# A change to a kernel

A Trainium2 kernel in Tile. Each change is traced through the code before it is run; then its result is given, and at the end why.

## The inputs

From the reference program:

~~~python
D_MODEL = 1024
BATCH = 1
SEQ = 128
DEPTH = 1
DEC_BATCH = 1
DEC_SEQ = 512
PAST_LEN = 128
GRID_W = 64
D_A = 512
NH_A = 4
DH_A = D_A // NH_A
CHUNK = 128
D_B = 512
CONV_W = 31
D_FF = 2816
FFN_CONV = 3
N_MOD = 6
SPLIT_SIZES = (D_A, D_A, D_A, D_A, NH_A, NH_A, NH_A, NH_A, 2 * D_B, D_MODEL, D_MODEL)
IN_COLS = 4 * D_A + 4 * NH_A + 2 * D_B + 2 * D_MODEL
FORGET_BIAS = 3.0
EPS = 1e-6
kernel_name = "hybrid_mlstm_conformer_dit_step"
_first_inputs = setup_inputs
_narrow_inputs = setup_inputs
~~~

The reference program's inputs, by name, type and shape:

~~~text
x_prompt: float32 [1, 128, 1024]
x_sample: float32 [1, 512, 1024]
c: float32 [1, 1024]
state_C: float32 [1, 1, 2, 4, 128, 128]
state_n: float32 [1, 1, 2, 4, 128]
state_m: float32 [1, 1, 2, 4]
c_ctx: float32 [1024]
w_ada: float32 [1, 1024, 6144]
b_ada: float32 [1, 6144]
norm1_g: float32 [1, 1024]
w_in: float32 [1, 1024, 5136]
b_in: float32 [1, 5136]
mlstm_norm_g: float32 [1, 512]
w_proj_a: float32 [1, 512, 1024]
conv_dw_w: float32 [1, 31, 512]
conv_dw_b: float32 [1, 512]
conv_ln_g: float32 [1, 512]
conv_ln_b: float32 [1, 512]
w_proj_b: float32 [1, 512, 1024]
w_out: float32 [1, 1024, 1024]
norm2_g: float32 [1, 1024]
w_up: float32 [1, 1024, 5632]
ffn_dw_w: float32 [1, 3, 3, 2816]
ffn_dw_b: float32 [1, 2816]
w_down: float32 [1, 2816, 1024]
final_norm_g: float32 [1024]
~~~

## The kernel

This version passes the check below. Parts that the changes do not touch are left out, as marked.

~~~python
from contextlib import ExitStack
import numpy as np
import concourse.bass as bass
import concourse.tile as tile
from concourse import mybir
from concourse._compat import with_exitstack
F32 = mybir.dt.float32
F32R = mybir.dt.float32r
BF16 = mybir.dt.bfloat16
AF = mybir.ActivationFunctionType
ALU = mybir.AluOpType
P = 128
D = 1024
KD = D // P
NCTX = 128
NLAT = 512
T = NCTX + NLAT
TH = T // 2
NH = 4
NCH = T // P
CONV_W = 31
PADW = 15
TF = 656
# ... lines 24 to 31 left out
QS = float(P) ** -0.5
# ... lines 33 to 35 left out
for _name, _w in [("c", 16), ("b_ada", 48), ("norm1_g", 8), ("b_q", 4), ("b_k", 4), ("b_o", 4), ("b_gi", 1),
# ... lines 37 to 40 left out
    _n += _w
NCOLS = _n
NSEL = 128 + 128 + 4 + 8 + 8
NMASK = 2 * 128
# ... lines 45 to 67 stand in the diff
        b += [("pb", k, m) for k in range(4)]
    for nm in ("woA", "woB"):
        b += [(nm, k, m) for m in range(8) for k in range(KD)]
    for nm in ("upA", "upB"):
        b += [(nm, k, m) for m in (0, NF, 1) for k in range(KD)]
    b += [("up", k, NF + 1) for k in range(KD)]
    for i, (fs, ks) in enumerate(zip(UPS, DNS)):
# ... lines 75 to 77 left out
        for nm, npre in (("dn", 2),) if i == 0 else (("dnA", 3), ("dnB", 0)):
            b += [(nm, f, m) for m in range(npre) for f in ks[:-1]]
            b += [(nm, ks[-1], m) for m in range(npre)]
            b += [(nm, f, m) for m in range(npre, 8) for f in ks]
    return b
BLOCKS = _blocks()
GB = 8
# ... lines 85 to 146 stand in the diff
    ctx: ExitStack,
    tc: tile.TileContext,
    xT: bass.AP,
    cols_d: bass.AP,
# ... lines 151 to 157 left out
    cst_d: bass.AP,
    yT: bass.AP,
    ocst: bass.AP,
    om: bass.AP,
# ... lines 162 to 170 stand in the diff
    wp = ctx.enter_context(tc.tile_pool(name="wp", bufs=3))
    sm = ctx.enter_context(tc.tile_pool(name="sm", bufs=2))
    pools = {}
    def psum_pools(nmm, nps):
        if pools:
            pools["stack"].close()
        pools["stack"] = st = ExitStack()
        pools["mm"] = st.enter_context(tc.tile_pool(name=f"mm{nmm}", bufs=nmm, space=bass.MemoryType.PSUM))
        pools["ps"] = st.enter_context(tc.tile_pool(name=f"ps{nps}", bufs=nps, space=bass.MemoryType.PSUM))
    psum_pools(2, 4)
    ctx.enter_context(tc.manual_schedule())
    first = ExitStack()
    adp = first.enter_context(tc.tile_pool(name="adp", bufs=6))
    def A(shape, dt=F32, name="a"):
        return ap.tile(shape, dt, tag="A", name=name)
    def small(shape, name):
        if shape[1] >= 64:
            return A(shape, name=name)
        return sm.tile(shape, F32, tag=name, name=name)
    def mm_ps():
        return pools["mm"].tile([P, 2, 512], F32, tag="mm", name="mm")
    def ps():
        return pools["ps"].tile([P, 512], F32, tag="ps", name="ps")
    def halves(t):
        return t[:, 0:T].rearrange("p (h n) -> p h n", h=2)
# ... lines 196 to 199 left out
    ident = sel[:, 0:128]
    adasel = sel[:, 128:256]
    sel8 = sel[:, 260:268]
    def col(name, i=0):
        a = _COLS[name][0] + i
        return cols[:, a:a + 1]
    def colr(name):
        a, b = _COLS[name]
        return cols[:, a:b]
    bidx = {b: i for i, b in enumerate(BLOCKS)}
    stage = {}
    ready = {}
# ... lines 212 to 226 left out
        ready[g] = (hi, lo)
    state = {"g": -1}
    def W(b, width=P):
# ... lines 230 to 237 left out
        hi, lo = ready[g]
        return hi[:, o * P:o * P + width], lo[:, o * P:o * P + width]
    def three(out, whl, xhl, first, last):
        (wh, wl), (xh, xl) = whl, xhl
        for o, s in out:
            PE.matmul(o, lhsT=wh, rhs=xh[:, s], start=first, stop=False)
        for o, s in out:
# ... lines 245 to 251 stand in the diff
        for i, k in enumerate(ks):
            three(outs, W((mat, k, m)), xs[i], first and i == 0, last and i == len(ks) - 1)
        return pt
    def split(src, name, hi=None, lo=None):
        hi = A([P, T], F32R, name + "h") if hi is None else hi
        lo = A([P, T], F32R, name + "l") if lo is None else lo
        S.activation(hi, src, AF.Copy)
        V.tensor_sub(lo, src, hi.bitcast(F32))
        return hi, lo
    ones32 = cp.tile([P, 32], F32, name="ones32")
    V.memset(ones32, 1.0)
    epsc = cp.tile([P, 1], F32, name="epsc")
    V.memset(epsc, EPS)
    bgrp = T // 4
    def colsum_into(pc, tile_, n, first, last):
# ... lines 267 to 273 stand in the diff
            pt = ps()
            for j in range(2):
                g = 2 * h + j
# ... lines 277 to 283 stand in the diff
        S.activation(y, src, AF.Sqrt, scale=scale, bias=epsc)
        v = small([P, w], name + "v")
        V.tensor_scalar(v, src, scale, EPS, op0=ALU.mult, op1=ALU.add)
        V.reciprocal(y, y)
        t = small([P, w], name + "t")
        V.tensor_mul(t, y, y)
        V.scalar_tensor_tensor(t, t, -0.5, v, op0=ALU.mult, op1=ALU.mult)
        V.scalar_tensor_tensor(y, t, 1.5, y, op0=ALU.add, op1=ALU.mult)
        return y
# ... lines 293 to 312 left out
    V.tensor_scalar(sc_pad[:, :, 0:2], th.rearrange("p (k c) -> p k c", c=2), 0.5, None, op0=ALU.mult)
    mods = cp.tile([P, 48, 2], F32, name="mods")
    sc1p = cp.tile([P, 8], F32, name="sc1p")
    V.tensor_scalar(sc1p, colr("b_ada")[:, 8:16], 1.0, None, op0=ALU.add)
    halfc = cp.tile([P, 40], F32, name="halfc")
    HC = {}
    o = 0
    for nm in ("b_ua", "b_ub", "b_o", "mlstm_g", "ln_g", "ln_b", "b_ga", "b_gb"):
        a, b = _COLS[nm]
# ... lines 322 to 329 stand in the diff
    ada1_load(2)
    load(1)
    sqrt_table()
    pc = ps()
    for j in range(KD):
        sq = A([P, T], name="sq")
        S.activation(sq, x[j], AF.Square)
        colsum_into(pc, sq, bgrp, j == 0, j == KD - 1)
    r1 = rstd(pc[:, 0:bgrp], bgrp, 1.0 / D, "rs")
# ... lines 339 to 346 left out
    hs = []
# ... lines 348 to 385 left out
    pu = [[t[:, h, 0:TH] for h in range(2)] for t in pu] + [[ps()[:, 0:TH] for h in range(2)]]
    for j in range(KD + 1):
        if j < KD:
            if j > 0:
                mrows.append(ada1(j))
                ada1_mods(j, mrows[j])
            first_h(j)
            if 0 < j < KD - 3:
                ada1_load(j + 3)
# ... lines 395 to 403 stand in the diff
            for h in range(2):
                S.activation(y[:, HALF[h]], pa[h], AF.Identity, scale=0.5, bias=hcol("b_ua", m))
        else:
            S.activation(halves(y), pa[:, :, 0:TH], AF.Identity, scale=0.5, bias=hcol("b_ua", m))
        return y
    def glu_b(m, y, pb):
        t = A([P, T], name="gt")
        if isinstance(pb, list):
            for h in range(2):
                S.activation(t[:, HALF[h]], pb[h], AF.Tanh, scale=0.5, bias=hcol("b_ub", m))
# ... lines 414 to 434 left out
    def add_conv(m, g):
        for j in [MID] + [j for j in range(CONV_W) if j != MID]:
            od.later("conv", lambda m=m, g=g, j=j: conv_tap(m, g, j), m % 2)
# ... lines 438 to 440 left out
    for m in range(1, 4):
        y = y1 if m == 1 else glu_a(m, mtile("u", m, range(KD), hs))
        pb = mtile("u", m + 4, range(KD), hs)
        add_conv(m, glu_b(m, y, pb))
    modp = cp.tile([P, 32, 2, 2], F32, name="modp")
    cb = []
    def ada_cond():
        for c in range(2):
            for i in range(2):
                t = A([P, 512], name="cb")
                Q.dma_start(t, crow_d[c:c + 1, 512 * i:512 * i + 512].to_broadcast([P, 512]))
                e = A([P, 512], name="cbt")
                S.activation(e, t, AF.Tanh, scale=0.5)
                V.scalar_tensor_tensor(t, e, 1.0, t, op0=ALU.add, op1=ALU.mult)
                V.tensor_scalar(t, t, 0.5, None, op0=ALU.mult)
                cb.append(t)
    adq = {}
    def ada_load(n):
        if n < 64:
            t, i = divmod(n, 2)
            st = sp.tile([P, 512], F32, tag="ad", name="ad", bufs=2)
            Q.dma_start(st, ada2_d[t, :, 512 * i:512 * i + 512])
            adq[n] = st
    def ada_tile(n, c):
# ... lines 465 to 468 left out
        junk = sm.tile([P, 512], BF16, tag="junk", name="junk", bufs=1)
        V.scalar_tensor_tensor(junk, st, 1.0, cb[2 * c + i], op0=ALU.mult, op1=ALU.mult,
                               accum_out=modp[:, t, i, c:c + 1])
        if c == 1:
            adq.pop(n)
            ada_load(n + 2)
    def ada_done(a, b):
# ... lines 476 to 504 stand in the diff
    for k in range(KD):
        w = W(("v", k, 0), 512)
        for c in range(NCH):
            tok = slice(c * P, (c + 1) * P)
            three([(pv[c], slice(0, 512))], (hs[k][0][:, tok], hs[k][1][:, tok]), w, k == 0, k == KD - 1)
    for c in range(NCH):
        V.tensor_tensor(va[c][:, :, 0:P], pv[c].rearrange("p (a b) -> p a b", a=NH),
                        vb.rearrange("p (a b) -> p a b", a=NH), op=ALU.add)
    pg = mtile("g", 0, range(KD), hs)
    GR = 64
    FW, BW = slice(0, 4), slice(32, 36)
    ca = cp.tile([P, NCH, P], F32, name="ca")
    ej = cp.tile([P, NCH, GR], F32, name="ej")
    decb = cp.tile([P, 8, NCH], F32, name="decb")
    ones64 = cp.tile([GR, P], F32, name="ones64")
    V.memset(ones64, 1.0)
    MR = A([P, T], F32R, name="MR")
    IR = A([P, T], F32R, name="IR")
    def gates():
# ... lines 524 to 529 left out
        S.activation(az, az, AF.Exp, scale=-1.0)
        S.activation(az, az, AF.Ln, bias=1.0)
        V.tensor_sub(lf, lf, az)
        keep = A([GR, T], name="keep")
        G.memset(keep, 1.0)
        for c in range(NCH):
            G.memset(keep[FW, c * P:c * P + 1], 0.0)
            G.memset(keep[BW, c * P + P - 1:c * P + P], 0.0)
        bc = A([GR, T], name="bc")
        G.memset(bc, 0.0)
        dd = A([GR, T], name="dd")
        G.memset(dd, 0.0)
# ... lines 542 to 548 stand in the diff
        V.tensor_sub(arow, gi, bc)
        for c in range(2, NCH):
# ... lines 551 to 557 stand in the diff
        V.tensor_tensor_scan(M[BW, P - 1::-1], dd[BW, P - 1::-1], arow[BW, P - 1::-1], 0.0,
                             op0=ALU.add, op1=ALU.max)
        V.tensor_tensor_scan(M[BW, T - 1:P - 1:-1], dd[BW, T - 1:P - 1:-1], arow[BW, T - 1:P - 1:-1], m0[BW],
                             op0=ALU.add, op1=ALU.max)
        M3 = M.rearrange("p (c l) -> p c l", l=P)
        b3 = bc.rearrange("p (c l) -> p c l", l=P)
        mp = small([GR, NCH], "mp")
        ml = small([GR, NCH], "ml")
        bl = small([GR, NCH], "bl")
        G.memset(mp, 0.0)
        G.memset(ml, 0.0)
        G.memset(bl, 0.0)
# ... lines 570 to 572 left out
        me = small([GR, NCH], "me")
        V.tensor_add(me, ml, bl)
        V.tensor_copy(mp[FW, 1:2], m0[FW])
        V.tensor_copy(mp[FW, 2:NCH], me[FW, 1:NCH - 1])
# ... lines 577 to 583 stand in the diff
        V.tensor_add(mj, bc, M)
        inter = A([GR, T], name="inter")
        V.tensor_tensor(inter.rearrange("p (c l) -> p c l", l=P), mp[:, :].unsqueeze(2).to_broadcast([GR, NCH, P]),
                        M3, op=ALU.subtract)
        S.activation(inter, inter, AF.Exp)
        dec = small([GR, NCH], "dec")
        V.tensor_sub(dec, mp, ml)
        S.activation(dec, dec, AF.Exp)
        for src, dst in ((M, MR), (inter, IR)):
            V.tensor_copy(dst[0:GR, :], src)
            V.tensor_sub(dst[GR:P, :], src, dst[0:GR, :].bitcast(F32))
# ... lines 595 to 601 stand in the diff
            PE.transpose(pt[:, P:P + GR], mj[:, c * P:(c + 1) * P], ident[0:GR, 0:GR])
# ... lines 603 to 615 stand in the diff
    Q.dma_start(mk0, mask_d)
    maskb = cp.tile([P, 2, 4, P], BF16, name="maskb")
    for d in range(2):
        V.tensor_copy(maskb[:, d], mk0[:, d * P:(d + 1) * P].unsqueeze(1).to_broadcast([P, 4, P]))
    identb = cp.tile([P, P], BF16, name="identb")
# ... lines 621 to 773 stand in the diff
            for h in range(2):
                s = slice(2 * nz * h, 2 * nz * (h + 1))
# ... lines 776 to 785 stand in the diff
                s = slice(2 * nz * h, 2 * nz * (h + 1))
                V.tensor_mul(z[m][:, s], z[m][:, s], rb[h])
            V.tensor_scalar(z[m], z[m], hcol("ln_g", m), hcol("ln_b", m), op0=ALU.mult, op1=ALU.add)
            t = A([P, TF], name="zt")
            S.activation(t, z[m], AF.Tanh)
            y = A([P, T], name="zy")
            V.scalar_tensor_tensor(y[:, 0:NCTX], t[:, 0:NCTX], 1.0, z[m][:, 0:NCTX], op0=ALU.add, op1=ALU.mult)
# ... lines 793 to 827 stand in the diff
                tag = ("g1", "m2", "m2", "g2")[n // 16]
                for c in range(2):
                    od.later(tag, lambda n=n, c=c: ada_tile(n, c))
                for n1, a, b in ((15, 0, 8), (47, 8, 24), (63, 24, 32)):
                    if n == n1:
                        od.later(tag, lambda a=a, b=b: ada_done(a, b))
        sg = [sgt.pop(("ga", m)), sgt.pop(("gb", m))]
        for i, (nm, src) in enumerate((("pa", hA), ("pb", zs))):
            pt = mtile(nm, m, range(4), src)
            V.scalar_tensor_tensor(halves(sg[i]), halves(sg[i]), 1.0, pt[:, :, 0:TH], op0=ALU.add, op1=ALU.mult)
        V.tensor_add(sg[0], sg[0], sg[1])
        if m < NA2 // 2:
            mg.append(split(sg[0], "mg", A2([P, T], F32R, "mgh"), A2([P, T], F32R, "mgl")))
        else:
            mg.append(split(sg[0], "mg"))
    PIECES = [[(0, 0, NCTX), (1, NCTX, TH)], [(1, TH, T)]]
    def mhalf(mat, m, ks, xs, h, pt=None, first=True, last=True):
        pt = mm_ps()[:, h, 0:TH] if pt is None else pt
        for i, k in enumerate(ks):
            three([(pt, HALF[h])], W((mat, k, m)), xs[i], first and i == 0, last and i == len(ks) - 1)
        return pt
    def residual(xj, pt, gate, h):
        for c, a, b in PIECES[h]:
            V.scalar_tensor_tensor(xj[:, a:b], pt[:, a - h * TH:b - h * TH], gate[:, c:c + 1], xj[:, a:b],
# ... lines 852 to 858 left out
    hgrp = TH // 4
    def norm_add(m, h, pc):
        sq = A([P, TH], name="sq2")
        S.activation(sq, x2[m][:, HALF[h]], AF.Square)
        pend.append((sq, pc, m))
    def norm_flush():
        while pend:
            sq, pc, m = pend.pop(0)
            colsum_into(pc, sq, hgrp, m == 0, m == 7)
    def bcast_half(r):
        pt = ps()
# ... lines 870 to 876 stand in the diff
    def norm2(h, pc):
        if h == 0:
            od.need("m2")
            V.tensor_scalar(a2, mods[:, 32:40, :], 1.0, None, op0=ALU.add)
            V.tensor_mul(a2, a2, colr("norm2_g").unsqueeze(2).to_broadcast([P, 8, 2]))
# ... lines 882 to 888 stand in the diff
            t = A([P, TH], name="h2")
            V.tensor_mul(t, x2[j][:, s], rb)
            for c, a, b in PIECES[h]:
                V.tensor_scalar(t[:, a - h * TH:b - h * TH], t[:, a - h * TH:b - h * TH], a2[:, j, c:c + 1],
# ... lines 893 to 899 stand in the diff
    t_n2 = []
    for h in range(2):
        pc2 = None
        for m in range(8):
            pt = mhalf(("woA", "woB")[h], m, range(KD), mg, h)
            if m == 0:
                pc2 = ps()
# ... lines 907 to 921 left out
    def ffn_gate(f, pgt):
# ... lines 923 to 926 left out
        acc = A([P, TF], name="acc")
# ... lines 928 to 956 left out
    for h in range(2):
        if h == 1:
            od.finish(t_n2[1])
        for pt, m in zip(pts, first3):
            mhalf(("upA", "upB")[h], m, range(KD), h2, h, pt=pt[:, h, 0:TH])
            if h == 1 and m == 0:
                ge0 = ffn_gate(0, pt)
            if h == 1 and m == NF:
                ffn_act(0, ge0, pt)
    ge1 = ffn_gate(1, pts[2])
    ffn_act(1, ge1, mtile("up", NF + 1, range(KD), h2))
    for f in UPS[0][2:]:
        ffn_tile(f)
    ks = DNS[0]
    pts = [mtile("dn", m, ks[:-1], [acts[f] for f in ks[:-1]], last=False) for m in range(2)]
    od.need("g2")
    for m in range(8):
        if m < 2:
            pt = mtile("dn", m, ks[-1:], [acts[ks[-1]]], pt=pts[m], first=False)
        else:
            pt = mtile("dn", m, ks, [acts[f] for f in ks])
        for h in range(2):
            residual(x2[m], pt[:, h, 0:TH], g2c[:, m, :], h)
    for f in ks:
        acts.pop(f)
    for f in UPS[1]:
        ffn_tile(f)
# ... lines 984 to 997 stand in the diff
        npre = 3 if h == 0 else 0
        pts = [mhalf(mat, m, ks[:-1], [acts[f] for f in ks[:-1]], h, last=False) for m in range(npre)]
        for m in range(8):
            if m < npre:
                pt = mhalf(mat, m, ks[-1:], [acts[ks[-1]]], h, pt=pts[m], first=False)
            else:
                pt = mhalf(mat, m, ks, [acts[f] for f in ks], h)
            if m == 0:
                pc3 = ps()
# ... lines 1007 to 1017 left out
def _layout(inputs):
# ... lines 1019 to 1026 left out
    at = 0
    for nm, w in (("q", 512), ("k", 512), ("v", 512), ("o", 512), ("if", 4), ("ff", 4), ("ib", 4), ("fb", 4),
                  ("u", 1024), ("ga", 1024), ("gb", 1024)):
# ... lines 1030 to 1038 left out
    for nm in ("q", "k", "o", "ga", "gb"):
# ... lines 1040 to 1090 left out
    for nm, key in (("wo", "w_out"), ("up", "w_up"), ("dn", "w_down")):
# ... lines 1092 to 1095 left out
    for i, (nm, k, m) in enumerate(BLOCKS):
        w[i] = mats[nm][k * P:(k + 1) * P, m * P:(m + 1) * P]
    a["w"] = np.ascontiguousarray(np.transpose(w.reshape(NGRP, GB, P, P), (0, 2, 1, 3))).reshape(NGRP, P, GB * P)
    C = f["state_C"][0, 0].reshape(8, P, P)
# ... lines 1100 to 1104 left out
def kernel(**inputs):
# ... lines 1106 to 1109 left out
    arrays, args = {}, []
    for name in _INS:
        a = np.ascontiguousarray(lay[name])
        arrays[f"in_{name}"] = a
        args.append(nc.dram_tensor(f"in_{name}", a.shape, mybir.dt.from_np(a.dtype), kind="ExternalInput").ap())
    for name, shape in _OUTS:
        args.append(nc.dram_tensor(f"out_{name}", shape, F32, kind="ExternalOutput").ap())
# ... lines 1117 to 1120 left out
    cs = np.transpose(r["out_ocst"], (1, 0, 2)).reshape(1, 1, 2, NH, P, P + 1)
# ... lines 1122 to 1129 left out
~~~

## The check

Each version is built for the chip and then run in the instruction-level simulator with its race detector on. The run must end, and the outputs must be finite and agree with the reference within bounds. A version can fail by a data race, a semaphore race, a deadlock, NaN or inf, wrong values, a read of memory that it has not written, or a refusal by the build. The simulator fills memory that was never written with NaN and refuses most reads of bytes that still belong to an earlier tile. Tile gives a tile its slot at its first write; tiles of one tag take their slots in the order in which the code first writes them, while other ready work may be reordered; a deadlock over slots is found when the kernel is built. The race detector takes semaphore waits and drains, with what follows from them, as order. Queue order serves between TensorE's matmuls and transposes, except in the row-tile case below; on another engine it does not order a compute instruction's write after an earlier compute instruction's read, whatever the distance. It also counts as data races, when nothing orders them, two engines on one PSUM bank and 32-partition quadrant, reads included; two matmuls from different row tiles of one tiling mode into one bank and quadrant; and two Pool instructions in which different Q7 cores both read or both write the same 16 partitions, the cores being counted from each operand's start partition. A wait on an engine's compute instruction covers its earlier compute instructions. Most reads of SBUF or PSUM bytes last written under another tensor's name are refused, padding included.

## Change 1, to the kernel above

~~~diff
--- before.py
+++ after.py
@@ -45,23 +45,25 @@
 UPS = [list(range(0, NFH + 1)), list(range(NFH + 1, NF))]
 DNS = [list(range(0, NFH)), list(range(NFH, NF))]
 NPRE = 2
-NPOST = 2
-NA = 48
-NA2 = 10
+NA = 38
+NA2 = 18
+NB = 19
+NC2 = 11
+SLACK = 600.0
+KQ = [("k", 0), ("k", 1), ("q", 0), ("q", 1), ("k", 2), ("k", 3), ("q", 2), ("q", 3)]
 def _blocks():
     b = []
     for k in range(KD):
         b += [("u", k, 0), ("u", k, 4), ("u", k, 1)]
     for c in (5, 2, 6, 3, 7):
         b += [("u", k, c) for k in range(KD)]
-    b += [("k", k, m) for m in range(4) for k in range(KD)]
+    b += [(nm, k, m) for nm, m in KQ[:4] for k in range(KD)]
     b += [("v", k, m) for k in range(KD) for m in range(4)]
     b += [("g", k, 0) for k in range(KD)]
-    b += [("q", k, m) for m in range(4) for k in range(KD)]
-    b += [(nm, k, m) for m in range(NPRE) for nm in ("ga", "gb") for k in range(KD)]
+    b += [(nm, k, m) for nm, m in KQ[4:] for k in range(KD)]
     b += [("o", k, m) for m in range(4) for k in range(KD)]
     for m in range(8):
-        for mm in range(NPRE, NPRE + NPOST) if m == 0 else (m + NPRE + NPOST - 1,):
+        for mm in range(NPRE) if m == 0 else (m + NPRE - 1,):
             if mm < 8:
                 b += [(nm, k, mm) for nm in ("ga", "gb") for k in range(KD)]
         b += [("pa", k, m) for k in range(4)]
@@ -85,62 +87,109 @@
 NSTART = 2 * GB
 NGRP = -(-len(BLOCKS) // GB)
 class _Timed:
-    def __init__(self, eng, clock, key):
-        self._eng, self._clock, self._key = eng, clock, key
+    def __init__(self, eng, order, key):
+        self._eng, self._order, self._key = eng, order, key
     def __getattr__(self, name):
         fn = getattr(self._eng, name)
         def call(*args, **kw):
-            out = kw.get("out", args[0] if args else None)
-            n = 1
-            for d in out.shape[1:]:
-                n *= d
-            fast = name in ("tensor_scalar", "tensor_copy", "memset")
-            self._clock.add(self._key, (125 if name == "scalar_tensor_tensor" else 75) + n / (1.92 if fast else 0.96))
+            ops = [a for a in (*args, *kw.values()) if hasattr(a, "tensor")]
+            self._order.issue(self._key, name, ops, kw)
             return fn(*args, **kw)
         return call
 class _Order:
+    LAT = 150.0
     def __init__(self):
-        self.now = 0.0
         self.free = {}
+        self.ready = {}
         self.side = []
         self.bg = {}
-    def add(self, key, ns):
-        self.free[key] = max(self.free.get(key, 0.0), self.now) + ns
+        self.line = None
+    @property
+    def now(self):
+        return self.free.get("PE", 0.0)
+    @staticmethod
+    def _size(ap):
+        n = 1
+        for d in ap.shape[1:]:
+            n *= d
+        return n
+    def cost(self, key, name, ops, kw):
+        n = self._size(ops[0])
+        if key == "PE":
+            n = self._size(ops[2])
+            if ops[2].tensor.dtype == F32:
+                if kw.get("tile_position") is not None:
+                    return n / 2.4 + 10
+                return max(4 * n / 2.4, 213.0) if n >= P else 410.0
+            return n / 2.4 + 3 if n >= 256 or ops[2].tensor.dtype == BF16 else 213.0
+        if key == "S":
+            return 95 + n / 1.2 + (93 if "accum_out" in kw else 0)
+        if key == "V":
+            fast = name in ("tensor_scalar", "tensor_copy", "memset")
+            if name == "reciprocal":
+                return 70 + 6.2 * n
+            return (125 if name == "scalar_tensor_tensor" else 75) + n / (1.92 if fast else 0.96)
+        if key == "G":
+            return 70 + n * 1.1
+        return ops[0].shape[0] * n * 4 / 360.0
+    def issue(self, key, name, ops, kw):
+        out, ins = ops[0], ops[1:]
+        acc = kw.get("accum_out")
+        t = max([self.free.get(key, 0.0)] + [self.ready.get(a.tensor.name, 0.0) for a in ins if a is not acc])
+        if key == "Q":
+            t = max(t, self.now)
+        if key == "PE" and not kw.get("start", True):
+            pass
+        elif key in ("V", "S", "G"):
+            t = max(t, self.ready.get(out.tensor.name, 0.0) - self.LAT)
+        t += self.cost(key, name, ops, kw)
+        self.free[key] = t
+        done = t + (2000.0 if key == "Q" else self.LAT)
+        for a in (out,) if acc is None else (out, acc):
+            self.ready[a.tensor.name] = done
+        if self.line is not None and key != "PE":
+            self.line[0] = max(self.line[0], done)
     def spawn(self, gen):
-        t = [self.now, gen, False]
+        t = [0.0, gen, False]
         self.side.append(t)
         self._go(t)
         return t
     def _go(self, t):
+        outer, self.line = self.line, t
+        t[0] = self.now
         try:
-            t[0] = self.now + 1000.0 * (next(t[1]) or 0.0)
+            t[0] += 1000.0 * (next(t[1]) or 0.0)
         except StopIteration:
             t[2] = True
             self.side.remove(t)
-    def step(self, ns):
-        self.now += ns
+        self.line = outer
+    def step(self):
         for t in list(self.side):
             if not t[2] and t[0] <= self.now:
                 self._go(t)
-        while self.bg and self.free.get("V", 0.0) < self.now + 600.0:
+        while self.bg and self.free.get("V", 0.0) < self.now + SLACK:
             self.fill()
     def finish(self, *tasks):
         for t in tasks:
             while not t[2]:
-                self.now = max(self.now, t[0])
-                self.step(0.0)
-                if not t[2] and t[0] <= self.now:
-                    self._go(t)
+                first = min((s for s in self.side), key=lambda s: s[0])
+                self.free["PE"] = max(self.now, first[0])
+                self._go(first)
+                self.step()
     def later(self, tag, fn, lane=0):
         self.bg.setdefault(lane, []).append((tag, fn))
     def fill(self):
+        outer, self.line = self.line, None
         lane = next(iter(self.bg))
         work = self.bg.pop(lane)
         work.pop(0)[1]()
         if work:
             self.bg[lane] = work
+        self.line = outer
+    def waits(self, tag):
+        return any(t == tag for work in self.bg.values() for t, _ in work)
     def need(self, tag):
-        while any(t == tag for work in self.bg.values() for t, _ in work):
+        while self.waits(tag):
             self.fill()
 @with_exitstack
 def tile_trunk(
@@ -162,9 +211,8 @@
 ):
     nc = tc.nc
     od = _Order()
-    V = _Timed(nc.vector, od, "V")
-    S, G, PE = nc.scalar, nc.gpsimd, nc.tensor
-    Q = nc.sync
+    V, S, G, PE, Q = (_Timed(e, od, k) for e, k in ((nc.vector, "V"), (nc.scalar, "S"), (nc.gpsimd, "G"),
+                                                    (nc.tensor, "PE"), (nc.sync, "Q")))
     cp = ctx.enter_context(tc.tile_pool(name="cp", bufs=1))
     ap = ctx.enter_context(tc.tile_pool(name="ap", bufs=NA))
     sp = ctx.enter_context(tc.tile_pool(name="sp", bufs=3))
@@ -245,7 +293,7 @@
             PE.matmul(o, lhsT=wh, rhs=xl[:, s], start=False, stop=False)
         for o, s in out:
             PE.matmul(o, lhsT=wl, rhs=xh[:, s], start=False, stop=last)
-        od.step(3 * sum((s.stop - s.start) for _, s in out) / 2.4)
+        od.step()
     def mtile(mat, m, ks, xs, pt=None, first=True, last=True):
         pt = mm_ps() if pt is None else pt
         outs = [(pt[:, h, 0:TH], HALF[h]) for h in range(2)]
@@ -267,7 +315,6 @@
         for g in range(4):
             PE.matmul(pc[32 * g:32 * g + 32, 0:n], lhsT=ones32, rhs=tile_[:, g * n:(g + 1) * n],
                       start=first, stop=last, tile_position=(0, 32 * g))
-        od.now += n / 0.6
     def bcast(r, n):
         out = []
         for h in range(2):
@@ -277,7 +324,6 @@
                 PE.matmul(pt[:, j * n:(j + 1) * n], lhsT=sel[:, 256 + g:257 + g].to_broadcast([P, P]), rhs=r,
                           start=True, stop=True)
             out.append(pt[:, 0:2 * n])
-        od.now += 4 * n / 0.6
         return out
     def rstd(src, w, scale, name):
         y = small([P, w], name + "y")
@@ -322,8 +368,6 @@
         V.tensor_scalar(halfc[:, o:o + b - a], cols[:, a:b], 0.5, None, op0=ALU.mult)
         HC[nm] = o
         o += b - a
-    bqs = cp.tile([P, 4], F32, name="bqs")
-    V.tensor_scalar(bqs, colr("b_q"), QS, None, op0=ALU.mult)
     ada1_load(0)
     ada1_load(1)
     load(0)
@@ -395,9 +439,6 @@
         if j >= 1:
             u0_k(j - 1)
     first.close()
-    ap2 = ctx.enter_context(tc.tile_pool(name="ap2", bufs=NA2))
-    def A2(shape, dt=F32, name="b"):
-        return ap2.tile(shape, dt, tag="B", name=name)
     def glu_a(m, pa):
         y = A([P, T], name="gy")
         if isinstance(pa, list):
@@ -476,29 +517,35 @@
         V.tensor_add(mods[:, 16 + a:16 + b, :], modp[:, a:b, 0, :], modp[:, a:b, 1, :])
         V.tensor_add(mods[:, 16 + a:16 + b, :], mods[:, 16 + a:16 + b, :],
                      colr("b_ada")[:, 16 + a:16 + b].unsqueeze(2).to_broadcast([P, b - a, 2]))
+    mid = ExitStack()
+    bp = mid.enter_context(tc.tile_pool(name="bp", bufs=NB))
+    cp2 = mid.enter_context(tc.tile_pool(name="cp2", bufs=NC2))
+    P1 = P + 1
+    def B(shape, name):
+        return bp.tile(shape, F32, tag="B", name=name)
+    def C2(shape, name):
+        return cp2.tile(shape, F32, tag="C", name=name)
     kT = []
-    ktm = []
-    def k_tokens():
-        for c in range(NCH):
-            pt = ps()
-            for h in range(NH):
-                PE.transpose(pt[:, h * P:(h + 1) * P], kT[h][:, c * P:(c + 1) * P], ident)
-            od.now += 870.0
-            t = A2([P, NH, P], name="ktm")
-            S.activation(t, pt.rearrange("p (h d) -> p h d", h=NH), AF.Copy)
-            ktm.append(t)
-            yield 2.0
-    for m in range(4):
-        pt = mtile("k", m, range(KD), hs)
-        t = A([P, T], name="k")
-        S.activation(halves(t), pt[:, :, 0:TH], AF.Identity, bias=col("b_k", m))
-        kT.append(t)
-    vb = A([P, 512], name="vb")
+    qT = []
+    bqs = cp.tile([P, 4], F32, name="bqs")
+    V.tensor_scalar(bqs, colr("b_q"), QS, None, op0=ALU.mult)
+    def kq_tile(nm, m):
+        pt = mtile(nm, m, range(KD), hs)
+        t = A([P, T], name=nm)
+        if nm == "k":
+            S.activation(halves(t), pt[:, :, 0:TH], AF.Identity, bias=col("b_k", m))
+            kT.append(t)
+        else:
+            S.activation(halves(t), pt[:, :, 0:TH], AF.Identity, scale=QS, bias=bqs[:, m:m + 1])
+            qT.append(t)
+    for nm, m in KQ[:4]:
+        kq_tile(nm, m)
+    vb = B([P, 512], "vb")
     Q.dma_start(vb, vbias_d.to_broadcast([P, 512]))
     va = []
     for c in range(NCH):
-        t = A2([P, NH, P + 1], name="v")
-        G.memset(t[:, :, P:P + 1], 1.0)
+        t = B([P, NH, P1], "v")
+        G.memset(t[:, :, P:P1], 1.0)
         va.append(t)
     pv = [mm_ps(), mm_ps()]
     pv = [pv[c // 2][:, c % 2, :] for c in range(4)] + [ps()]
@@ -542,7 +589,7 @@
         M = A([GR, T], name="M")
         G.memset(M, 0.0)
         pk1 = A([P, T], name="pk1")
-        yield 1.0
+        yield
         V.tensor_tensor_scan(bc[FW, :], keep[FW, :], lf[FW, :], 0.0, op0=ALU.mult, op1=ALU.add)
         V.tensor_tensor_scan(bc[BW, ::-1], keep[BW, ::-1], lf[BW, ::-1], 0.0, op0=ALU.mult, op1=ALU.add)
         arow = pk1[0:GR, :]
@@ -551,7 +598,7 @@
             V.tensor_copy(dd[FW, c * P:c * P + 1], bc[FW, c * P - 1:c * P])
         for c in range(1, NCH - 1):
             V.tensor_copy(dd[BW, c * P + P - 1:c * P + P], bc[BW, (c + 1) * P:(c + 1) * P + 1])
-        yield 1.0
+        yield
         m0 = col("m0")
         V.tensor_tensor_scan(M[FW, 0:P], dd[FW, 0:P], arow[FW, 0:P], 0.0, op0=ALU.add, op1=ALU.max)
         V.tensor_tensor_scan(M[FW, P:T], dd[FW, P:T], arow[FW, P:T], m0[FW], op0=ALU.add, op1=ALU.max)
@@ -577,7 +624,7 @@
         V.tensor_copy(mp[BW, NCH - 1:NCH], m0[BW])
         V.tensor_copy(mp[BW, 1:NCH - 1], me[BW, 2:NCH])
         Q.dma_start(om, me[:, 0:1])
-        yield 1.0
+        yield
         V.tensor_tensor(pk1[GR:P, :].rearrange("p (c l) -> p c l", l=P), arow.rearrange("p (c l) -> p c l", l=P),
                         ml[:, :].unsqueeze(2).to_broadcast([GR, NCH, P]), op=ALU.subtract)
         mj = A([GR, T], name="mj")
@@ -595,7 +642,7 @@
         dg = small([GR, 8, NCH], "dg")
         V.tensor_tensor(dg, sel8[0:GR, :].unsqueeze(2).to_broadcast([GR, 8, NCH]),
                         dec[:, :].unsqueeze(1).to_broadcast([GR, 8, NCH]), op=ALU.mult)
-        yield 8.0
+        yield
         for c in range(NCH):
             pt = ps()
             PE.transpose(pt[:, 0:P], pk1[:, c * P:(c + 1) * P], ident)
@@ -603,13 +650,10 @@
             V.tensor_copy(ca[:, c, 0:GR], pt[:, 0:GR])
             S.activation(ca[:, c, GR:P], pt[:, GR:P], AF.Exp)
             S.activation(ej[:, c, :], pt[:, P:P + GR], AF.Exp, scale=-1.0)
-            od.now += 600.0
-            yield 0.8
+            yield
         pt = ps()
         PE.matmul(pt[:, 0:8 * NCH], lhsT=ones64, rhs=dg.rearrange("p a b -> p (a b)"), start=True, stop=True)
         V.tensor_copy(decb.rearrange("p a b -> p (a b)"), pt[:, 0:8 * NCH])
-    t_gates = od.spawn(gates())
-    t_ktm = od.spawn(k_tokens())
     Ca = cp.tile([P, 8, P + 1], F32, name="Ca")
     Q.dma_start(Ca, cst_d)
     mk0 = A([P, NMASK], name="mk0")
@@ -621,153 +665,164 @@
     V.tensor_copy(identb, ident)
     selM = cp.tile([P, 8], F32R, name="selM")
     V.tensor_copy(selM, sel[:, 268:276])
-    qT = []
-    for m in range(4):
-        pt = mtile("q", m, range(KD), hs)
-        t = A([P, T], name="q")
-        S.activation(halves(t), pt[:, :, 0:TH], AF.Identity, scale=QS, bias=bqs[:, m:m + 1])
-        qT.append(t)
-    od.finish(t_gates, t_ktm)
     hf_ = {}
     hA = []
-    sgo = []
-    P1 = P + 1
+    sgo = {}
+    PR = {}
+    def setup(p):
+        hd = (2 * p, 2 * p + 1)
+        kq, E, qp = [], [], {}
+        for c in range(NCH):
+            tok = slice(c * P, (c + 1) * P)
+            pt = ps()
+            for i, h in enumerate(hd):
+                PE.transpose(pt[:, i * P:(i + 1) * P], kT[h][:, tok], ident)
+            for i, h in enumerate(hd):
+                PE.matmul(pt[:, (2 + i) * P:(3 + i) * P], lhsT=kT[h][:, tok], rhs=qT[h][:, tok],
+                          start=True, stop=True)
+            t = B([P, 2, 2, P], "kq")
+            S.activation(t, pt.rearrange("p (a h l) -> p a h l", a=2, h=2), AF.Copy)
+            kq.append(t)
+            E.append(B([P, 2, 2, P], "E"))
+            yield
+        pe = ps()
+        for d in range(2):
+            for i, h in enumerate(hd):
+                o = pe[:, (2 * d + i) * P:(2 * d + i + 1) * P]
+                PE.matmul(o, lhsT=identb, rhs=maskb[:, d, 0, :], start=True, stop=False)
+                PE.matmul(o, lhsT=selM[:, 4 * d + h:4 * d + h + 1].to_broadcast([P, P]), rhs=MR[:, 0:P],
+                          start=False, stop=True)
+        for d in range(2):
+            for i, h in enumerate(hd):
+                S.activation(E[0][:, d, i, :], pe[:, (2 * d + i) * P:(2 * d + i + 1) * P], AF.Exp, scale=-1.0,
+                             bias=ca[:, 0, 32 * d + h:32 * d + h + 1])
+        PR[p] = (kq, E, qp)
+        yield
+        for d in range(2):
+            for i, h in enumerate(hd):
+                lhs = selM[:, 4 * d + h:4 * d + h + 1].to_broadcast([P, P])
+                pe = ps()
+                PE.matmul(pe, lhsT=identb, rhs=maskb[:, d].rearrange("p a b -> p (a b)"), start=True, stop=False)
+                PE.matmul(pe, lhsT=lhs, rhs=MR[:, P:T], start=False, stop=True)
+                for c in range(1, NCH):
+                    S.activation(E[c][:, d, i, :], pe[:, (c - 1) * P:c * P], AF.Exp, scale=-1.0,
+                                 bias=ca[:, c, 32 * d + h:32 * d + h + 1])
+                pi = ps()
+                PE.matmul(pi, lhsT=lhs, rhs=IR[:, P:T], start=True, stop=True)
+                qq = B([P, NLAT], "qp")
+                V.tensor_mul(qq, qT[h][:, P:T], pi)
+                qp[d, i] = qq
+                yield
+    def scan(p, d):
+        kq, E, qp = PR[p]
+        hd = (2 * p, 2 * p + 1)
+        order = list(range(NCH)) if d == 0 else [0] + list(range(NCH - 1, 0, -1))
+        row = 32 * d
+        def pre(c, last):
+            V.tensor_mul(E[c][:, d], kq[c][:, 1], E[c][:, d])
+            if last:
+                return None
+            kw = C2([P, 2, P], "kw")
+            for i, h in enumerate(hd):
+                V.tensor_scalar(kw[:, i, :], kq[c][:, 0, i, :], ca[:, c, GR + row + h:GR + row + h + 1], None,
+                                op0=ALU.mult)
+            return kw
+        kw = pre(order[0], False)
+        for n, c in enumerate(order):
+            last = n == NCH - 1
+            yield
+            if not last:
+                pk = ps()
+                for i, h in enumerate(hd):
+                    PE.matmul(pk[:, i * P1:(i + 1) * P1], lhsT=kw[:, i, :], rhs=va[c][:, h, :], start=True, stop=True)
+            pn = ps()
+            for i, h in enumerate(hd):
+                o = pn[:, i * P1:(i + 1) * P1]
+                if c > 0:
+                    PE.matmul(o, lhsT=qp[d, i][:, (c - 1) * P:c * P], rhs=Ca[:, 4 * d + h, :], start=True, stop=False)
+                PE.matmul(o, lhsT=E[c][:, d, i, :], rhs=va[c][:, h, :], start=(c == 0), stop=True)
+            if c == 0:
+                cs = C2([P, 2, P1], "cs")
+                V.tensor_copy(cs, pk[:, 0:2 * P1].rearrange("p (a b) -> p a b", a=2))
+                Q.dma_start(ocst[:, 4 * d + 2 * p:4 * d + 2 * p + 2, :], cs)
+            elif not last:
+                for i, h in enumerate(hd):
+                    V.scalar_tensor_tensor(Ca[:, 4 * d + h, :], Ca[:, 4 * d + h, :], decb[:, 4 * d + h, c:c + 1],
+                                           pk[:, i * P1:(i + 1) * P1], op0=ALU.mult, op1=ALU.add)
+            rd = sm.tile([P, 2], F32, tag="rd", name="rd", bufs=4)
+            den = pn[:, 0:2 * P1].rearrange("p (a b) -> p a b", a=2)[:, :, P:P1]
+            S.activation(rd.unsqueeze(2), den, AF.Abs)
+            V.tensor_max(rd, rd, ej[:, c, row + 2 * p:row + 2 * p + 2])
+            V.reciprocal(rd, rd)
+            first = (p, c) not in hf_
+            if first:
+                hf_[p, c] = C2([P, 2, P], "hf")
+            for i in range(2):
+                num = pn[:, i * P1:i * P1 + P]
+                if first:
+                    S.activation(hf_[p, c][:, i, :], num, AF.Identity, scale=rd[:, i:i + 1])
+                else:
+                    V.scalar_tensor_tensor(hf_[p, c][:, i, :], num, rd[:, i:i + 1], hf_[p, c][:, i, :],
+                                           op0=ALU.mult, op1=ALU.add)
+            if not last:
+                kw = pre(order[n + 1], n + 1 == NCH - 1)
+    def head_out(p):
+        hd = (2 * p, 2 * p + 1)
+        hA.extend((A([P, T], F32R, "hAh"), A([P, T], F32R, "hAl")) for _ in hd)
+        sa = small([P, NCH, 2], "sa")
+        sq = C2([P, 2, P], "hsq")
+        for c in range(NCH):
+            for i in range(2):
+                S.activation(sq[:, i, :], hf_[p, c][:, i, :], AF.Square, accum_out=sa[:, c, i:i + 1])
+        r = rstd(sa.rearrange("p a b -> p (a b)"), 2 * NCH, 1.0 / P, "hr")
+        while any(h not in sgo for h in hd):
+            yield
+        for c in range(NCH):
+            hh = hf_.pop((p, c))
+            for i in range(2):
+                V.tensor_scalar(hh[:, i, :], hh[:, i, :], r[:, 2 * c + i:2 * c + i + 1], None, op0=ALU.mult)
+            yield
+            pt = ps()
+            for i in range(2):
+                PE.transpose(pt[:, i * P:(i + 1) * P], hh[:, i, :], ident)
+            tok = slice(c * P, (c + 1) * P)
+            t = C2([P, 2, P], "ha")
+            for i, h in enumerate(hd):
+                V.tensor_mul(t[:, i, :], pt[:, i * P:(i + 1) * P], sgo[h][:, tok])
+            for i, h in enumerate(hd):
+                S.activation(hA[h][0][:, tok], t[:, i, :], AF.Copy)
+            for i, h in enumerate(hd):
+                V.tensor_sub(hA[h][1][:, tok], t[:, i, :], hA[h][0][:, tok].bitcast(F32))
+            yield
     def mlstm():
-        QK = []
-        for c in range(NCH):
-            pq = ps()
-            for h in range(NH):
-                PE.matmul(pq[:, h * P:(h + 1) * P], lhsT=kT[h][:, c * P:(c + 1) * P],
-                          rhs=qT[h][:, c * P:(c + 1) * P], start=True, stop=True)
-            od.now += 870.0
-            t = A([P, NH, P], name="qk")
-            S.activation(t, pq.rearrange("p (h l) -> p h l", h=NH), AF.Copy)
-            QK.append(t)
-            yield 0.8
-        qps = []
-        for i in range(8):
-            pi = ps()
-            PE.matmul(pi, lhsT=selM[:, i:i + 1].to_broadcast([P, P]), rhs=IR[:, P:T], start=True, stop=True)
-            qq = A([P, NLAT], name="qp")
-            V.tensor_mul(qq, qT[i % 4][:, P:T], pi)
-            qps.append(qq)
-            od.now += 216.0
-            yield 0.8
-        for d in range(2):
-            qp = qps[4 * d:4 * d + 4]
-            E = []
-            for h in range(NH):
-                i = 4 * d + h
-                e = A([P, T], name="E")
-                lhs = selM[:, i:i + 1].to_broadcast([P, P])
-                for a, b in ((0, P), (P, T)):
-                    pe = ps()
-                    PE.matmul(pe[:, 0:b - a], lhsT=identb,
-                              rhs=maskb[:, d].rearrange("p a b -> p (a b)")[:, 0:b - a], start=True, stop=False)
-                    PE.matmul(pe[:, 0:b - a], lhsT=lhs, rhs=MR[:, a:b], start=False, stop=True)
-                    for c in range(a // P, b // P):
-                        S.activation(e[:, c * P:(c + 1) * P], pe[:, c * P - a:(c + 1) * P - a], AF.Exp, scale=-1.0,
-                                     bias=ca[:, c, 32 * d + h:32 * d + h + 1])
-                od.now += 700.0
-                E.append(e)
-                yield 1.2
-            order = list(range(NCH)) if d == 0 else [0] + list(range(NCH - 1, 0, -1))
-            row = 32 * d
-            def pre(c):
-                for h in range(NH):
-                    V.tensor_mul(E[h][:, c * P:(c + 1) * P], QK[c][:, h, :], E[h][:, c * P:(c + 1) * P])
-                kw = A([P, NH, P], name="kw")
-                for h in range(NH):
-                    V.tensor_scalar(kw[:, h, :], ktm[c][:, h, :], ca[:, c, GR + row + h:GR + row + h + 1], None,
-                                    op0=ALU.mult)
-                return kw
-            kw = pre(order[0])
-            yield 1.0
-            for n, c in enumerate(order):
-                last = n == NCH - 1
-                if not last:
-                    pk = [ps(), ps()]
-                    for h in range(NH):
-                        PE.matmul(pk[h // 2][:, (h % 2) * P1:(h % 2 + 1) * P1], lhsT=kw[:, h, :], rhs=va[c][:, h, :],
-                                  start=True, stop=True)
-                    od.now += 870.0
-                pn = [ps(), ps()]
-                for h in range(NH):
-                    o = pn[h // 2][:, (h % 2) * P1:(h % 2 + 1) * P1]
-                    if c > 0:
-                        PE.matmul(o, lhsT=qp[h][:, (c - 1) * P:c * P], rhs=Ca[:, 4 * d + h, :], start=True, stop=False)
-                    PE.matmul(o, lhsT=E[h][:, c * P:(c + 1) * P], rhs=va[c][:, h, :], start=(c == 0), stop=True)
-                od.now += 1300.0
-                yield 0.8
-                if c == 0:
-                    cs = A([P, NH, P1], name="cs")
-                    for i in range(2):
-                        V.tensor_copy(cs[:, 2 * i:2 * i + 2, :], pk[i][:, 0:2 * P1].rearrange("p (a b) -> p a b", a=2))
-                    Q.dma_start(ocst[:, 4 * d:4 * d + 4, :], cs)
-                elif not last:
-                    for h in range(NH):
-                        V.scalar_tensor_tensor(Ca[:, 4 * d + h, :], Ca[:, 4 * d + h, :],
-                                               decb[:, 4 * d + h, c:c + 1],
-                                               pk[h // 2][:, (h % 2) * P1:(h % 2 + 1) * P1],
-                                               op0=ALU.mult, op1=ALU.add)
-                rd = small([P, NH], "rd")
-                for i in range(2):
-                    den = pn[i][:, 0:2 * P1].rearrange("p (a b) -> p a b", a=2)[:, :, P:P1]
-                    S.activation(rd[:, 2 * i:2 * i + 2].unsqueeze(2), den, AF.Abs)
-                V.tensor_max(rd, rd, ej[:, c, row:row + NH])
-                V.reciprocal(rd, rd)
-                if d == 0:
-                    hf_[c] = A([P, NH, P], name="hf")
-                for h in range(NH):
-                    num = pn[h // 2][:, (h % 2) * P1:(h % 2) * P1 + P]
-                    if d == 0:
-                        S.activation(hf_[c][:, h, :], num, AF.Identity, scale=rd[:, h:h + 1])
-                    else:
-                        V.scalar_tensor_tensor(hf_[c][:, h, :], num, rd[:, h:h + 1], hf_[c][:, h, :],
-                                               op0=ALU.mult, op1=ALU.add)
-                if not last:
-                    kw = pre(order[n + 1])
-                yield 2.5
-    def head_out():
-        hA.extend((A([P, T], F32R, "hAh"), A([P, T], F32R, "hAl")) for _ in range(NH))
-        rs = []
-        for c in range(NCH):
-            hh = hf_[c]
-            ss = sm.tile([P, NH], F32, tag="ss", name="ss", bufs=NCH)
-            sq = A([P, NH, P], name="hsq")
-            for h in range(NH):
-                S.activation(sq[:, h, :], hh[:, h, :], AF.Square, accum_out=ss[:, h:h + 1])
-            rs.append(ss)
-        sa = small([P, NCH, NH], "sa")
-        for c in range(NCH):
-            V.tensor_copy(sa[:, c, :], rs[c])
-        r = rstd(sa.rearrange("p a b -> p (a b)"), NCH * NH, 1.0 / P, "hr")
-        yield 2.0
-        for c in range(NCH):
-            hh = hf_[c]
-            for h in range(NH):
-                V.tensor_scalar(hh[:, h, :], hh[:, h, :], r[:, NH * c + h:NH * c + h + 1], None, op0=ALU.mult)
-            yield 0.6
-            pt = ps()
-            for h in range(NH):
-                PE.transpose(pt[:, h * P:(h + 1) * P], hh[:, h, :], ident)
-            od.now += 870.0
-            tok = slice(c * P, (c + 1) * P)
-            for h in range(NH):
-                t = A([P, P], name="ha")
-                V.tensor_mul(t, pt[:, h * P:(h + 1) * P], sgo[h][:, tok])
-                S.activation(hA[h][0][:, tok], t, AF.Copy)
-                V.tensor_sub(hA[h][1][:, tok], t, hA[h][0][:, tok].bitcast(F32))
-            yield 0.8
+        while not t_gates[2]:
+            yield
+        for p in range(2):
+            while len(qT) < 2 * p + 2 or len(kT) < 2 * p + 2:
+                yield
+            t = od.spawn(setup(p))
+            while not t[2]:
+                yield
+            ts_ = [od.spawn(scan(p, d)) for d in range(2)]
+            while not all(t[2] for t in ts_):
+                yield
+            t_ho.append(od.spawn(head_out(p)))
+    t_ho = []
+    t_gates = od.spawn(gates())
+    t_ml = od.spawn(mlstm())
+    for nm, m in KQ[4:]:
+        kq_tile(nm, m)
     nz = TF // 4
     zs = []
     def conv_norm():
+        while od.waits("conv"):
+            yield
         pc = ps()
         for m in range(4):
             colsum_into(pc, z[m], nz, m == 0, m == 3)
         mu = small([P, nz], "mu")
         V.tensor_scalar(mu, pc[:, 0:nz], 1.0 / 512, None, op0=ALU.mult)
-        yield 0.8
+        yield
         mb = bcast(mu, nz)
         pc = ps()
         for m in range(4):
@@ -776,10 +831,10 @@
                 V.tensor_sub(z[m][:, s], z[m][:, s], mb[h])
             sq = A([P, TF], name="zsq")
             S.activation(sq, z[m], AF.Square)
-            yield 1.5
+            yield
             colsum_into(pc, sq, nz, m == 0, m == 3)
         rz = rstd(pc[:, 0:nz], nz, 1.0 / 512, "rs")
-        yield 3.0
+        yield
         rb = bcast(rz, nz)
         for m in range(4):
             for h in range(2):
@@ -793,35 +848,34 @@
             V.scalar_tensor_tensor(y[:, NCTX:T], t[:, NCTX + PADW:T + PADW], 1.0, z[m][:, NCTX + PADW:T + PADW],
                                    op0=ALU.add, op1=ALU.mult)
             zs.append(split(y, "z"))
-            yield 1.0
+            yield
     sgt = {}
     def gate_tile(nm, m):
         pt = mtile(nm, m, range(KD), hs)
         t = A([P, T], name=nm)
         S.activation(halves(t), pt[:, :, 0:TH], AF.Tanh, scale=0.5, bias=hcol("b_" + nm, m))
         sgt[nm, m] = t
-    t_ml = od.spawn(mlstm())
-    for m in range(NPRE):
-        for nm in ("ga", "gb"):
-            gate_tile(nm, m)
     for m in range(4):
         pt = mtile("o", m, range(KD), hs)
         t = A([P, T], name="sgo")
         S.activation(halves(t), pt[:, :, 0:TH], AF.Tanh, scale=0.5, bias=hcol("b_o", m))
         V.tensor_scalar(t, t, 1.0, hcol("mlstm_g", m), op0=ALU.add, op1=ALU.mult)
-        sgo.append(t)
-    od.finish(t_ml)
-    od.need("conv")
-    t_ho = od.spawn(head_out())
+        sgo[m] = t
     t_cn = od.spawn(conv_norm())
     mg = []
+    ap2 = None
+    def A2(shape, dt=F32, name="b"):
+        return ap2.tile(shape, dt, tag="B", name=name)
     for m in range(8):
-        for mm in range(NPRE, NPRE + NPOST) if m == 0 else (m + NPRE + NPOST - 1,):
+        for mm in range(NPRE) if m == 0 else (m + NPRE - 1,):
             if mm < 8:
                 gate_tile("ga", mm)
                 gate_tile("gb", mm)
         if m == 0:
-            od.finish(t_ho, t_cn)
+            od.finish(t_ml)
+            od.finish(t_cn, *t_ho)
+            mid.close()
+            ap2 = ctx.enter_context(tc.tile_pool(name="ap2", bufs=NA2))
             psum_pools(3, 2)
             ada_cond()
             for n in range(64):
@@ -870,7 +924,6 @@
         for g in range(4):
             PE.matmul(pt[:, g * hgrp:(g + 1) * hgrp], lhsT=sel[:, 256 + g:257 + g].to_broadcast([P, P]), rhs=r,
                       start=True, stop=True)
-        od.now += 4 * hgrp / 0.6
         return pt[:, 0:TH]
     a2 = cp.tile([P, 8, 2], F32, name="a2")
     h2 = []
@@ -882,7 +935,7 @@
             for j in range(KD):
                 h2.append((A([P, T], F32R, "h2h"), A([P, T], F32R, "h2l")))
         r2 = rstd(pc[:, 0:hgrp], hgrp, 1.0 / D, "rs")
-        yield 3.0
+        yield
         rb = bcast_half(r2)
         s = HALF[h]
         for j in range(KD):
@@ -893,7 +946,7 @@
                                 mods[:, 24 + j, c:c + 1], op0=ALU.mult, op1=ALU.add)
             S.activation(h2[j][0][:, s], t, AF.Copy)
             V.tensor_sub(h2[j][1][:, s], t, h2[j][0][:, s].bitcast(F32))
-            yield 0.5
+            yield
     od.need("g1")
     g1h = cp.tile([P, 8, 2], F32, name="g1h")
     V.tensor_scalar(g1h, mods[:, 16:24, :], 0.5, None, op0=ALU.mult)
@@ -984,14 +1037,14 @@
     ks = DNS[1]
     def final(h, pc):
         r3 = rstd(pc[:, 0:hgrp], hgrp, 1.0 / D, "rs")
-        yield 3.0
+        yield
         rb = bcast_half(r3)
         s = HALF[h]
         for j in range(KD):
             V.scalar_tensor_tensor(x2[j][:, s], x2[j][:, s], col("final_g", j), rb, op0=ALU.mult, op1=ALU.mult)
             Q.dma_start(yT[j, :, s], x2[j][:, s])
             if h == 0:
-                yield 0.5
+                yield
     for h in range(2):
         mat = ("dnA", "dnB")[h]
         pc3 = None
~~~

### Trace

1. The hunks, in order.
 - Constants: `NA` 48→38, `NA2` 10→18, new `NB = 19`, `NC2 = 11`, `SLACK`, `KQ`. `NPOST` goes, and `_blocks` follows `KQ` and the new gate order.
 - `_Timed`/`_Order`: all five engines are wrapped, and a cost model keeps the clock. It decides only where side generators are spliced into the code order.
 - `three`, `colsum_into`, `bcast`, `bcast_half`: hand clock updates go.
 - `A2` moves. New pools `bp` (tag "B") and `cp2` (tag "C") sit on the stack `mid`, and `bqs` moves down.
 - `kq_tile` replaces the k and q loops; `vb` and `va` move to `bp`.
 - `gates`: yields lose their numbers.
 - mLSTM: rewritten per head pair as `setup`, `scan`, `head_out`, `mlstm`.
 - `conv_norm` waits on `od.waits("conv")`. The output loop finishes the tasks, closes `mid`, opens `ap2`.
 - `norm2`, `final`: bare yields.

2. Weight order. `_blocks` now gives k0, k1, q0, q1, v, g, k2, k3, q2, q3, o, then for m = 0 the gates 0 and 1, and for m ≥ 1 gate m + 1. The code calls `kq_tile` on `KQ[:4]`, v, g, `KQ[4:]`, o, and gates `range(NPRE)` or `m + NPRE - 1`. Both follow the same sequence, and side tasks call no `W`. Closed by `for nm, m in KQ[4:]`.

3. `setup` and `scan` data. `pt` columns 0–255 hold two transposed k tiles and 256–511 hold two QK products; the rearrange `"p (a h l)"` puts k at a = 0 and QK at a = 1. `pre` multiplies `kq[c][:, 1]` into `E[c][:, d]` and takes `kq[c][:, 0, i, :]` for `kw`. Head index 2p + i matches `Ca[:, 4 * d + h, :]`, and `ej[:, c, row + 2 * p:row + 2 * p + 2]` matches `rd` of two columns. Is any E part read unwritten? All of `E[0]` is written in the first pair of loops, and chunks 1–4 for every d and i before `scan` is spawned. Closed by `while not t[2]` after `od.spawn(setup(p))`.

4. PSUM accumulation. In `pn`, head 0's two-matmul group ends before head 1's begins, with disjoint columns 0–128 and 129–257. The Trainium skill's PSUM page says a first matmul clears the bits of the bank, not its data, so head 0's finished sums survive. The four groups of `pe` likewise run one after another. Two columns of 129 fp32 are 1032 bytes, within one 2 KiB bank. Closes.

5. Pool "B", 19 slots. `vb` 1, `v` 5, then kq 5, E 5, qp 4 for p = 0, which is 20. `vb` is last read in the `va` adds, long before the last `qp`, so 19 live tiles fit. Pair 1 starts after both scans of pair 0 are issued, so their 14 slots return. Closes exactly.

6. Pool "C", 11 slots. If `head_out(0)` still waits for `sgo`, five hf of pair 0 are live. Scans of pair 1 in alternation then reach ten hf plus two kw at d = 1, n = 2: 12 against 11. Is that reached? `sgo[0]` and `sgo[1]` come after six mtiles following the spawn, each 8 × 6 matmuls of 136 ns, about 6.5 µs, so near 39 µs. `gates`, `setup(0)`, five dependent scan steps and `setup(1)` must pass before that point. It probably comes later; possible but not shown.

7. Space. Old: 48 × 2624 + 10 × 2560 = 151,552 bytes. New with `mid`: 38 × 2624 = 99,712, plus 19 × 2080 = 39,520, plus 11 × 1056 = 11,616, total 150,848. With `ap2`: 99,712 + 18 × 2560 = 145,792. Both are lower. Closes.

8. Pool "A", 38 slots, at m = 0 after the two `od.finish` calls. Which tiles still have readers in later code?
 - `hs`: eight (hi, lo) pairs, read by `gate_tile` until the gate with mm = 7. 16 tiles.
 - `sgt`: ga0, gb0, ga1, gb1. 4 tiles.
 - `hA`: `A([P, T], F32R, "hAh"), A([P, T], F32R, "hAl")` for four heads, read by "pa" up to m = 7. 8 tiles.
 - `zs`: `split(y, "z")` defaults to `A`, read by "pb" up to m = 7. 8 tiles.
 That is 36. The allocation of `hs` is in left-out lines. Space argues that it is in A: 151,552 bytes of old A and A2, plus sixteen tiles of 2560 (40,960), is 192,512. Three buffers of hi and lo weights of 1024 fp32 columns (24,576, if each has them) make 217,088, above the about 208 KiB that the Trainium skill's SBUF page calls usable. So `hs` outside A would hardly have fitted the passing version.

9. `ada_cond()` then runs four trips, each with `t = A([P, 512], name="cb")`, kept in `cb`, and `e = A([P, 512], name="cbt")`. Trip 1: t1 is 37, e1 is 38. Trip 2: e1 is freed by `V.scalar_tensor_tensor(t, e, 1.0, t, ...)`, so t2 takes slot 38. Then e2 needs a 39th slot. The cb tiles are read by `ada_tile` work queued later, so t1 and t2 stay. What could free one? The first release is ga0 or gb0, in the combine after "pa" and "pb" of m = 0. On VectorE that follows the multiply that needs e2. Under `tc.manual_schedule()` with code order on the queue, the release sits behind the waiter. The old count here was 16 + 8 + 8 + 8 + 4 + 1 = 45 of 48, so it fitted.

10. Could reordering on VectorE rescue it? Suppose the m = 0 and m = 1 combines slipped ahead of the cb work; `mg` now goes wholly to `A2`, as 8 < 18 // 2. Without that slip, look at m = 1: hs 16, cb 4, hA 8, zs 8, ga1 and gb1 make 38. The gates ga2 and gb2 want slots 39 and 40. Their matmuls hold two of the three `mm` buffers, "pa" of m = 1 takes the third, and "pb" follows when "pa" is evacuated. That might still let `tensor_add` free one tile if the queues ran independently, but only if step 9 was passed. So the demand of 40–41 exceeds 38 at two places, and only broad reordering escapes.

11. Remaining places. `finish` takes `min` over `self.side`, and a waiting task keeps its place there. `mlstm` bare waits get their time from `now`, which `finish` raises to the earliest task, so a spinning task can alternate with others. `conv_norm` waits for "conv", and `self.step()` drains background work only while VectorE's modelled time is under `now + SLACK`. The Python loops end once PE time catches up. Pool closing: `mid.close()` follows the last `head_out`, so no B or C tile is used later. FFN slot use lies in left-out lines.

12. Weighing. The arithmetic, indices, PSUM and the B pool close. The "A" pool is the fault met first: 36 long-lived tiles, plus four kept cb tiles and a temporary, against 38 slots. The C pool is a second, schedule-dependent risk of the same class. The doubt is the unseen allocation of `hs`. Expected: the build finds a deadlock over the slots of tag "A" around `ada_cond`.

Verdict before the run: it deadlocks (chance of passing: 33 in 100).

### Result

The version deadlocked.

~~~text
DeadlockException: Deadlock detected!
Tile cbt_3183 (needed by I-3184, InstActivation from kernel.py::97) is waiting for a slot of tag 'A' of pool 'ap' (bufs=38); all of that tag's slots are held by cb_3175, cb_3181, ga_2841, ga_2978, gb_2916, gb_3058, hAh_2058, hAh_2060, hAh_2552, hAh_2554, hAl_2059, hAl_2061, hAl_2553, hAl_2555, hh_239, hh_262, hh_319, hh_364, hh_415, hh_460, hh_501, hh_552, hl_240, hl_263, hl_320, hl_365, hl_416, hl_461, hl_502, hl_553, zh_3122, zh_3134, zh_3146, zh_3158, zl_3123, zl_3135, zl_3147, zl_3159.
If the tiles on a line above must be live at the same time, raise bufs= for their tag or give some of them another tag.
  line 1170, in kernel: with tile.TileContext(nc) as tc:
~~~

## Trying a fix

Steps 8 and 9 found it: the message's 38 holders of `ap` (bufs=38) are the 36 counted tiles, cb_3175 and cb_3181; cbt_3183 is e2. Step 10's shortage at m = 1 goes too once cb and cbt leave tag A for `ap2`, with the last `mg` pair in A.

~~~diff
--- before.py
+++ after.py
@@ -489,7 +489,7 @@
         for c in range(2):
             for i in range(2):
-                t = A([P, 512], name="cb")
+                t = A2([P, 512], name="cb")
                 Q.dma_start(t, crow_d[c:c + 1, 512 * i:512 * i + 512].to_broadcast([P, 512]))
-                e = A([P, 512], name="cbt")
+                e = A2([P, 512], name="cbt")
                 S.activation(e, t, AF.Tanh, scale=0.5)
                 V.scalar_tensor_tensor(t, e, 1.0, t, op0=ALU.add, op1=ALU.mult)
@@ -891,5 +891,5 @@
             V.scalar_tensor_tensor(halves(sg[i]), halves(sg[i]), 1.0, pt[:, :, 0:TH], op0=ALU.add, op1=ALU.mult)
         V.tensor_add(sg[0], sg[0], sg[1])
-        if m < NA2 // 2:
+        if m < NA2 // 2 - 2:
             mg.append(split(sg[0], "mg", A2([P, T], F32R, "mgh"), A2([P, T], F32R, "mgl")))
         else:
~~~

After the two `od.finish` calls, tag A then peaks at 36 for m = 0 and m = 1. `ap2` holds four cb tiles plus seven `mg` pairs, 18 of 18; the cbt tiles are released earlier. The eighth pair enters A after `hs` is gone. No pool grows. The risk is the FFN: left-out lines likely place activations in A or `ap2`, and cb tiles live until the last `ada_tile`, so a second slot shortage could appear there. Chance of passing: 70 in 100.

The patched version deadlocked.

~~~text
DeadlockException: Deadlock detected!
Tile ah_6538 (needed by I-6540, InstActivation from kernel.py::97) is waiting for a slot of tag 'B' of pool 'ap2' (bufs=18); all of that tag's slots are held by ah_5646, ah_5752, ah_5883, ah_6014, ah_6145, ah_6276, ah_6407, al_5647, al_5753, al_5884, al_6015, al_6146, al_6277, al_6408, cb_3175, cb_3181, cb_3187, cb_3193.
Tile wst_6618 (needed by I-6619, InstDMACopy from kernel.py::97) is waiting for a slot of tag 'st' of pool 'sp' (bufs=3); all of that tag's slots are held by wst_6416, wst_6487, wst_6547.
If the tiles on a line above must be live at the same time, raise bufs= for their tag or give some of them another tag.
  line 1170, in kernel: with tile.TileContext(nc) as tc:
~~~

### A second try, on top of the first

The first fault is gone: no line names tag A, and `ada_cond` got through. The patch fell short, because it moved the four kept cb tiles into a pool that left-out FFN code also uses. The first line's 18 holders of `ap2` are seven ah, seven al and four cb; ah_6538, likely the eighth tile's activation, finds no slot. The cb tiles are freed only after the last `ada_tile` of tag g2, queued with `od.later`. `fill` may leave that work until `od.need("g2")`, which stands after `for f in UPS[0][2:]:`, so its readers lie behind the blocked activation. The second line, wst_6618 against `sp` (bufs=3), is likely the weight load stalled behind the same wait. The repair must issue the cb readers before that loop; seven pairs fit beside cb, and only two tiles come earlier.

~~~diff
--- before.py
+++ after.py
@@ -1019,4 +1019,5 @@
     ge1 = ffn_gate(1, pts[2])
     ffn_act(1, ge1, mtile("up", NF + 1, range(KD), h2))
+    od.need("g2")
     for f in UPS[0][2:]:
         ffn_tile(f)
~~~

All cb readers are then issued while at most two activation pairs sit in `ap2`, so four slots return and nine pairs can fit. The later `od.need("g2")` finds nothing queued. The two `ad` buffers are released by the same VectorE sequence, so draining early adds no cycle, and no space is added. What remains is whether the left-out rule sends at most nine pairs to `ap2` and leaves the rest of the FFN within 38 slots of A. Chance of passing: 71 in 100.

The patched version passed the check.

The run confirms the two patches together, not on a chip; neither the cbt move nor the lowered `mg` bound was tested alone. They cure both shortages and keep the change. "freed only after the last `ada_tile`" is loose: two cb tiles end at n = 62. "must issue the cb readers before that loop" is too strict: by the same count, any place before the eighth activation is early enough. The early drain gives up spreading leftover g2 work over the first `ffn_tile` calls. The later `od.need("g2")` is now redundant. That ah belongs to the FFN, and how many of its pairs go to `ap2`, rests on left-out lines; the run shows only that they fit.

## Why change 1 failed

Tiles of one tag share its `bufs` slots, and a slot returns only after its tile's last use, read or write. If every holder's last reader has to run behind the waiter, as the combine and the `ada_tile` work do here on VectorE's queue, nothing can let go. Before the change 48 slots covered the 45 tiles needed at this point; after it 41 are needed there, and `NA = 38` gives three fewer.

The second fault follows the same rule in `ap2`. Work queued with `od.later` has no place in the code order until `fill` issues it, so its readers may come after another allocation in the pool. Where the pool has no slots to spare, they must be able to run without the instruction that waits for a slot; issuing them, as `od.need` does here, before the allocation that needs the slots is the plain way.

On a chip. The build stops while the instructions are being ordered, so no program exists and nothing reaches a chip.

The trace in hindsight. The verdict was right. Steps 8 and 9 decided it. Step 8 rested on the left-out allocation of `hs`, inferred from space; the names in the first message settle it.

Step 11 is right that "a spinning task can alternate with others", but not for its reason. In `t[0] += 1000.0 * (next(t[1]) or 0.0)` Python reads `t[0]` before `next` runs, so what `issue` writes to `self.line[0]` is overwritten and a bare yield leaves `t[0]` at the `now` of its start. No sibling is then timed later than `now`, `finish` raises nothing, and its `self.step()` runs every task. Its "The Python loops end once PE time catches up" is unsupported: if only a waiting `conv_norm` is left, nothing in `finish` advances PE time. The build got past both `finish` calls, so that case did not arise. Step 1's "It decides only where side generators are spliced" does not hold either: with the printed yields, all bare, each `step` runs every side task, and what the clock decides there is when background work is filled, by VectorE's modelled time. Step 6's microseconds therefore do not place the splices. That work mattered in the second fault, in the FFN whose slot use step 11 left open.

Step 6's C-pool doubt is settled: all eight hA tiles held slots at the first stop, and the patched version keeps `NC2 = 11`. Step 10's second shortage at m = 1 was not reached in the failing version; with cb in `A2` the patched version needs 36 there.

To carry over. When a change cuts `bufs` of a shared tag or adds tiles to it, list every tile of that tag still awaiting a reader at each later allocation, temporaries included. Where they exceed the slots, check that some holder's last reader can run without the waiter; a reader that the code writes earlier is the plain case. Before moving tiles to another pool, make the same list there, and count queued work as a reader until it is issued.
